# A change to a kernel

A Trainium2 kernel in raw Bass. Each change is traced through the code before it is run; then its result is given, and at the end why.

## The inputs

From the reference program:

~~~python
D_MODEL = 1024
BATCH = 1
SEQ = 512
DEPTH = 2
N_MIXERS = 2
N_DN_LAYERS = (DEPTH + 1) // 2
N_MLA_LAYERS = DEPTH // 2
DN_NK = 8
DN_NV = 16
DN_DK = 128
DN_DV = 128
DN_K_DIM = DN_NK * DN_DK
DN_V_DIM = DN_NV * DN_DV
DN_CONV_CH = 2 * DN_K_DIM + DN_V_DIM
DN_IN = DN_CONV_CH + DN_V_DIM + 4 * DN_NV
DN_CONV_W = 5
DN_CONV_PAD = DN_CONV_W // 2
DN_CHUNK = 64
MLA_H = 8
MLA_NOPE = 128
MLA_ROPE = 64
MLA_V = 128
MLA_QR = 384
MLA_KVR = 256
MLA_IN = MLA_QR + MLA_KVR + MLA_ROPE
MLA_ROPE_THETA = 10000.0
MLA_QBLOCK = 128
N_EXPERTS = 16
N_GROUPS = 4
EXPERTS_PER_GROUP = N_EXPERTS // N_GROUPS
TOP_K = 2
D_FF_EXPERT = 256
DEEPNORM_ALPHA = (2 * DEPTH) ** 0.25
DEEPNORM_BETA = (8 * DEPTH) ** -0.25
LN_EPS = 1e-5
RMS_EPS = 1e-6
kernel_name = "hybrid_deltanet_mla_grouped_moe_deepnorm"
~~~

The reference program's inputs, by name, type and shape:

~~~text
x: float32 [1, 512, 1024]
positions: int32 [1, 512]
dn_w_in: float32 [1, 1024, 6208]
dn_conv_w: float32 [1, 5, 4096]
dn_a_log: float32 [1, 2, 16]
dn_dt_bias: float32 [1, 2, 16]
dn_norm_w: float32 [1, 128]
dn_w_out: float32 [1, 2048, 1024]
mla_w_in: float32 [1, 1024, 704]
mla_q_norm: float32 [1, 384]
mla_w_qb: float32 [1, 384, 1536]
mla_kv_norm: float32 [1, 256]
mla_w_kvb: float32 [1, 256, 2048]
mla_w_out: float32 [1, 1024, 1024]
ln1_g: float32 [2, 1024]
ln1_b: float32 [2, 1024]
ln2_g: float32 [2, 1024]
ln2_b: float32 [2, 1024]
router_w: float32 [1024, 16]
router_bias: float32 [16]
moe_w_gate: float32 [2, 16, 1024, 256]
moe_w_up: float32 [2, 16, 1024, 256]
moe_w_down: float32 [2, 16, 256, 1024]
~~~

## The kernel

This version passes the check below. Parts that the changes do not touch are left out, as marked.

~~~python
from contextlib import ExitStack
import numpy as np
import concourse.bass as bass
from concourse import mybir
ALU = mybir.AluOpType
ACT = mybir.ActivationFunctionType
AX = mybir.AxisListType
F32 = mybir.dt.float32
P = 128
D = 1024
SEQ = 512
TT = SEQ // P
KD = D // P
# ... lines 14 to 16 left out
NK, NV, DH = 8, 16, 128
K_OFF, V_OFF, Z_OFF, BA_OFF = NK * DH, 2 * NK * DH, 2 * NK * DH + NV * DH, 2 * NK * DH + 2 * NV * DH
# ... lines 19 to 21 left out
NL = LEVELS - BASE
NEG_EG, EG, BETA, COEF, EGL, GRAW = range(6)
C_ID, C_ONE, C_TF, C_TB, C_SF, C_SB = (P * n for n in range(6))
C_LEV = 6 * P
C_JLT = C_LEV + NL * P
C_FREQ = C_JLT + 16
C_BELOW = C_FREQ + 32
C_NUM = C_BELOW + 256
C_HALF = C_NUM + 16
C_EPS_K, C_EPS_O, C_EPS_LN, C_ZERO = (C_HALF + 8 * n for n in range(1, 5))
C_ROW = C_HALF + 40
C_BLK = C_ROW + 8 * P
C_UNIT = C_BLK + P
C_SIDE = C_UNIT + 8
# ... lines 36 to 42 stand in the diff
    c[:, C_ID:C_ID + P] = r == q
    c[:, C_ONE:C_ONE + P] = 1.0
    c[:, C_TF:C_TF + P] = r <= q
    c[:, C_TB:C_TB + P] = r >= q
    c[:, C_SF:C_SF + P] = r > q
    c[:, C_SB:C_SB + P] = r < q
    for l in range(BASE, LEVELS):
        b = 1 << l
        at = C_LEV + (l - BASE) * P
        c[:, at:at + P] = (r // (2 * b) == q // (2 * b)) & (r // b != q // b)
    i, j = np.arange(4)[:, None], np.arange(4)[None, :]
    c[:, C_JLT:C_JLT + 16] = (j < i).reshape(1, 16)
    c[:, C_BELOW:C_BELOW + 256] = (np.arange(16)[None, :] < np.arange(16)[:, None]).reshape(1, 256)
    c[:, C_NUM:C_NUM + 16] = np.arange(16)[None]
    for k in range(8):
        c[:, C_ROW + k * P:C_ROW + (k + 1) * P] = r == q // 8 * 8 + k
    c[:, C_BLK:C_BLK + P] = r // 8 == q // 8
    for at, value in ((C_HALF, -0.5), (C_EPS_K, 4.0 * RMS_EPS), (C_EPS_O, DH * RMS_EPS), (C_EPS_LN, LN_EPS), (C_ZERO, 0.0)):
        c[:, at:at + 8] = value
    eight = np.arange(8)[None, :]
    c[:, C_UNIT:C_UNIT + 8] = r % 8 == eight
    c[:, C_SIDE:C_SIDE + 8] = eight > r % 8
# ... lines 65 to 70 stand in the diff
class Uses:
    def __init__(self, names):
        self.at, self.per, self.before, last = {}, {}, {}, {}
        for name, bank in names:
            self.before[name] = last.get(bank)
            last[bank] = name
            self.at[name] = (bank, self.per.get(bank, 0))
            self.per[bank] = self.per.get(bank, 0) + 1
def phase(nc, ctx, prefix="", left=None, behind=()):
    made = []
    def end():
        if left is None:
            nc.clear_and_free_semaphores([*behind, *made])
            nc.all_engine_barrier()
        else:
            left.extend(made)
    def sem(name):
        made.append(nc.alloc_semaphore(name=prefix + name))
        return made[-1]
# ... lines 90 to 119 left out
def rsqrt(nc, t, pool, out, x, eps, added, count):
    row = lambda at: t["const"][:, at:at + out.shape[-1]]
# ... lines 122 to 124 left out
def delta_net(nc, t, dram):
# ... lines 126 to 128 left out
    c, ps, res, xT = t["const"], t["ps"], t["res"], t["xT"]
    ident, ones = c[:, C_ID:C_ID + P], c[:, C_ONE:C_ONE + P]
    tri = [c[:, C_TF:C_TF + P], c[:, C_TB:C_TB + P]]
    after = [c[:, C_SF:C_SF + P], c[:, C_SB:C_SB + P]]
    before = [after[1], after[0]]
    with ExitStack() as ctx:
        def sb(name, shape):
            return ctx.enter_context(nc.sbuf_tensor(name, shape, F32))
        sem = phase(nc, ctx)
        ring = [t["wgu"][:, r].rearrange("p a k f -> p (a k f)") for r in range(RING)]
        wqkv = ring[0].rearrange("p (c k n) -> p c k n", c=4, k=KD)
# ... lines 140 to 143 left out
        wz = t["wd"][:, 0].rearrange("p f n -> p (f n)").rearrange("p (k n) -> p k n", k=KD)
# ... lines 145 to 148 left out
        tap_all = sb("tap_all", [P, TAPS, 4 * NK])
# ... lines 150 to 174 left out
        wba = sb("wba", [P, KD, 4 * NV])
        ba = oT[:, 0, 0:2].rearrange("p a (b g) -> p (a b) g", g=4 * NV)
        cols = tapr[0:4 * KD, 0]
# ... lines 178 to 189 left out
        T_ready, U_ready = sem("T_ready"), sem("U_ready")
        beta_row_ready = sem("beta_row_ready")
        rows_in, R_ready, B_read, block_ready, turned_ready = (sem(n) for n in ("rows_in", "R_ready", "B_read", "block_ready", "turned_ready"))
        taps_kept, taps_ready, conv_ready, th_ready, silu_ready = (sem(n) for n in ("taps_kept", "taps_ready", "conv_ready", "th_ready", "silu_ready"))
        sq_ready, ss_ready, kq_ready, kqT_ready, v_ready = (sem(n) for n in ("sq_ready", "ss_ready", "kq_ready", "kqT_ready", "v_ready"))
        mask_ready = sem("mask_ready")
        xm_ready, W_ready = sem("xm_ready"), sem("W_ready")
        zt_ready, zs_ready = sem("zt_ready"), sem("zs_ready")
        r_ready, vs_ready, vn_ready, S_ready, o_step = (sem(n) for n in ("r_ready", "vs_ready", "vn_ready", "S_ready", "o_step"))
        oq_ready, ba_ready, dve_sums = sem("oq_ready"), sem("ba_ready"), sem("dve_sums")
        osq_ready, oss_ready, og_ready, oT_ready, y_ready = (sem(n) for n in ("osq_ready", "oss_ready", "og_ready", "oT_ready", "y_ready"))
        tap_ready, first_tap_ready, res_scaled = sem("tap_ready"), sem("first_tap_ready"), sem("res_scaled")
        zeroed, zero_filled = sem("zeroed"), sem("zero_filled")
        rs_ready, kq_rs_ready = sem("rs_ready"), sem("kq_rs_ready")
# ... lines 204 to 210 stand in the diff
        def read_of(name, i):
            h = i + 1
            if name[:-1] in ("tr", "proj", "z", "y", "oT", "end"):
                n = int(name[-1])
                if name[:-1] == "tr":
                    return (v_ready, h * 2 + n - 1) if n >= 2 else (kq_ready, h * 2 + 2 - n)
                return {"proj": (conv_ready, h * 4 + n + 1), "z": (zs_ready, i * 2 + n + 1),
                        "y": (y_ready, 1 + (i - 1) * 8 + n + 1), "end": (y_ready, 1 + i * 8 + n + 1), "oT": (oT_ready, 1 + i * 2 + n + 1)}[name[:-1]]
            if name in ("kT", "qT"):
                return kqT_ready, h * 2 + (1 if name == "kT" else 2)
            if name in ("KK", "KQ"):
                return (at_ready if name == "KK" else mask_ready), h * 2 + 2
            if name[0] == "B":
                return B_read, i * 7 + int(name[1]) + 1
# ... lines 225 to 235 left out
        def last_read(b, i):
            if b < 2:
                return (conv_ready, 4) if head_zero(i) else (y_ready, 1 + (i - 1) * 8)
# ... lines 239 to 249 left out
        def merged(which, h, l, tt=None):
            b = 1 << l
            whole = TU[:, which, 0, h]
# ... lines 253 to 267 left out
        def _(sp):
            x_dram = dram["x"][0].rearrange("(t p) n -> p t n", p=P)
            sp.dma_start(ident, dram["const"][:, C_ID:C_ID + P]).then_inc(ident_in, 16)
# ... lines 271 to 273 left out
            sp.dma_start(c[:, C_ONE:C_ROW], dram["const"][:, C_ONE:C_ROW]).then_inc(small_in, 16)
# ... lines 275 to 298 left out
            sp.dma_start(tapr[0:4 * NK, 1], tap_rows[P:5 * 4 * NK]).then_inc(taps_in, 16)
            for d in range(2):
                mask = dram["const"][:, (C_SB, C_SF)[d]:(C_SB, C_SF)[d] + P].rearrange("p (a n) -> p a n", a=1).to_broadcast([P, TT, P])
                sp.dma_start(later[:, d].rearrange("p (t n) -> p t n", t=TT), mask).then_inc(later_in, 16)
            sp.dma_start(c[:, C_ROW:], dram["const"][:, C_ROW:]).then_inc(rows_in, 16)
# ... lines 304 to 313 left out
            with sp.Fori(1, NK - 1) as n:
# ... lines 315 to 317 left out
            load_z(NK - 1, True)
            sp.wait_ge(zero_filled, 32)
            load_rows_of_norm(sp, t, dram, 1)
            for j, (name, layer) in enumerate((("ln1_g", 0), ("ln1_b", 0), ("ln1_g", 1), ("ln1_b", 1))):
                sp.dma_start(cols[j * KD:(j + 1) * KD], dram[name][layer].rearrange("(k p) -> k p", p=P)).then_inc(cols_in, 16)
            sp.wait_ge(conv_ready, NK * 4)
            load_gate_up(sp, t, dram, 0, 0)
            sp.wait_ge(v_ready, NK * 2)
            sp.wait_ge(kq_ready, NK * 2)
            sp.wait_ge(dec_ready, NK * 2)
            load_gate_up(sp, t, dram, 0, 1)
            sp.wait_ge(qkd_ready, NK * 4)
            load_gate_up(sp, t, dram, 0, 2)
            sp.wait_ge(U_ready, NK * 2 * NL)
            load_down(sp, t, dram, 0, 1)
            sp.wait_ge(zs_ready, NK * 2)
            load_down(sp, t, dram, 0, 0)
            sp.wait_ge(o_step, 1 + NK * 8)
# ... lines 336 to 338 left out
        def _(pe):
# ... lines 340 to 361 left out
            for tt in range(TT):
                for k in range(KD):
                    mm = pe.matmul(ps[2][:, tt * 64:(tt + 1) * 64], xT[:, k, tt * P:(tt + 1) * P], wba[:, k], start=k == 0, stop=k == KD - 1)
            mm.then_inc(full[2], 1)
            def project(uses, i, n, ct, part=(0, KD)):
                if part[0] == 0:
# ... lines 368 to 370 left out
                for k in range(*part):
                    mm = pe.matmul(bank[:], wqkv[:, ct, k], xT[:, k], start=k == 0, stop=k == KD - 1)
                if part[1] == KD:
# ... lines 374 to 384 left out
            def turn_taps():
# ... lines 386 to 388 left out
                pe.transpose(ps[2][:, P:5 * 4 * NK], tapr[0:4 * NK, 1], ident[0:4 * NK, 0:4 * NK]).then_inc(full[2], 1)
            for ct in range(4):
# ... lines 391 to 397 left out
                for kk in range(KD):
                    mm = pe.matmul(ps[b][:], wqkv[:, ct, kk], xT[:, kk], start=kk == 0, stop=kk == KD - 1)
# ... lines 400 to 433 left out
            def body(i, uses, with_next):
                fill = []
                def make_z(n, part=(0, KD)):
                    tt = Z_TILES[n]
                    name = f"z{n // 2}"
                    if n % 2 == 0 and part[0] == 0:
                        begin(uses, name, i)
                    bank = ps[uses.at[name][0]]
                    for k in range(*part):
                        mm = pe.matmul(bank[:, (n % 2) * 256:(n % 2) * 256 + 256], xT[:, k, tt * P:(tt + 1) * P], wz[:, k], start=k == 0, stop=k == KD - 1)
                    if n % 2 and part[1] == KD:
                        done(mm, uses, name)
                if with_next:
                    for ct in range(4):
                        for a in range(KD):
# ... lines 449 to 459 left out
                if not with_next:
                    pe.wait_ge(cols_in, 64)
                    pe.wait_ge(*last_read(2, i))
                    pe.matmul(ps[2][:, 0:4 * KD], cols[:], ident[0:4 * KD, 0:4 * KD], start=True, stop=True).then_inc(cols_turned, 1)
# ... lines 464 to 546 left out
                def turn_o():
                    banks = [begin(uses, f"oT{h}", i) for h in range(2)]
                    for n, tiles in enumerate(((1, 2), (0, 3))):
                        pe.wait_ge(og_ready, i * 2 + n + 1)
                        for h in range(2):
                            for tt in tiles:
                                mm = pe.transpose(banks[h][:, tt * P:(tt + 1) * P], zs[:, tt, h], ident)
# ... lines 554 to 559 left out
                            for h in range(2):
                                project_out(uses, "y", i, i - 1, n, h)
                        if n == 3:
                            turn_kq(uses, i, i + 1)
                        if n == 5:
                            scores(uses, i, i + 1)
                    turn_o()
                else:
                    for k in range(KD):
                        mm = pe.matmul(ps[3][:, 0:4 * NE], ones, wba[:, k], start=k == 0, stop=k == KD - 1)
                    mm.then_inc(weights_summed, 1)
                    turn_o()
                    for n in range(8):
                        for h in range(2):
# ... lines 574 to 584 stand in the diff
            turn_kq(FIRST_HEAD, -1, 0)
            scores(FIRST_HEAD, -1, 0)
            body(0, FIRST, True)
            with pe.Fori(1, NK - 1) as i:
                body(i, MAIN, True)
            body(NK - 1, LAST, False)
        @block.scalar
        def _(act):
            def got(uses, name, i):
                b, n = nth(uses, name, i)
                act.wait_ge(full[b], n + 1)
                return ps[b]
            act.sem_inc(oT_ready, 1)
            for n in range(8):
# ... lines 599 to 601 left out
                act.copy(xT[:, half * 4:half * 4 + 4, tt * P:(tt + 1) * P], ps[b][:].rearrange("p (k n) -> p k n", k=4)).then_inc(xT_ready, 1)
            act.wait_ge(full[2], 1)
            act.copy(ba.rearrange("p t g -> p (t g)"), ps[2][:, 0:256]).then_inc(ba_ready, 1)
# ... lines 605 to 632 left out
            def take_gates(n):
# ... lines 634 to 636 left out
                act.copy(gb[:], fields[:, :, :, 2 * n:2 * n + 2] if isinstance(n, int) else fields[:, :, :, bass.ds(2 * n, 2)]).then_inc(gb_ready, 1)
                beta = gt[:, BETA].rearrange("p t (d h) -> p d h t", d=2)
                for d in range(2):
                    ins = act.copy(bc[:, d].rearrange("p (h t) -> p h t", h=2), beta[:, d, 2 * n:2 * n + 2] if isinstance(n, int) else beta[:, d, bass.ds(2 * n, 2)])
# ... lines 641 to 651 left out
            def prepare_late(uses, i, n):
                for ct, name in ((1, "kT"), (0, "qT")):
                    bank = got(uses, name, i)
                    act.copy(kqT[:, ct].rearrange("p t n -> p (t n)"), bank[:]).then_inc(kqT_ready, 1)
            def body(i, uses, with_next):
# ... lines 657 to 660 left out
                for g in range(4):
                    bank = got(uses, f"G{g}", i)
                    act.copy(TU[:, 0, g % 2, g // 2].rearrange("p t n -> p (t n)"), bank[:]).then_inc(turned_ready, 1)
                for l in range(BASE, LEVELS):
                    for h in range(2):
# ... lines 666 to 669 left out
                        act.copy(W[:, h].rearrange("p t (a e b) -> p (t a) e b", e=2, b=1 << l), merged(1, h, l)).then_inc(W_ready, 1)
# ... lines 671 to 685 left out
                for step in range(4):
                    if step == 3:
                        square_o(0)
                    for d in range(2):
# ... lines 690 to 695 left out
                        act.copy(vn[:, d].rearrange("p h n -> p (h n)"), bank[:, 0:2 * P]).then_inc(vn_ready, 1)
# ... lines 697 to 700 left out
                def load_output(half):
                    if not head_zero(i):
                        act.wait_ge(y_ready, 1 + (i - 1) * 8 + 4 + half * 4)
                    at = slice(i * 2, i * 2 + 2) if isinstance(i, int) else bass.ds(i * 2, 2)
                    act.dma_start(wo[:, :, half * 512:(half + 1) * 512], wo_dram[:, at, half * 512:(half + 1) * 512]).then_inc(o_in[half], 16)
                def take_o():
                    for h in range(2):
                        bank = got(uses, f"oT{h}", i)
                        act.wait_ge(y_ready, 1 + i * 8)
# ... lines 710 to 742 left out
            with act.Fori(1, NK - 1) as i:
                body(i, MAIN, True)
            body(NK - 1, LAST, False)
            rows.on_scalar(act)
        @block.gpsimd
        def _(pool):
# ... lines 749 to 753 left out
            def take_taps(n):
# ... lines 755 to 759 left out
                for k in range(2):
                    nc.gpsimd.tensor_copy(taps[:, k:k + 1], tap_all[:, :, at(k * NK + n, 1)].rearrange("p j a -> p a j"))
                nc.gpsimd.tensor_copy(taps[:, 2:4], tap_all[:, :, at(2 * NK + 2 * n, 2)].rearrange("p j a -> p a j")).then_inc(taps_ready, 1)
# ... lines 763 to 791 left out
            with pool.Fori(1, NK - 1) as i:
                body(i, True)
            body(NK - 1, False)
            rows.on_gpsimd(pool)
        @block.vector
        def _(dve):
# ... lines 798 to 806 left out
            for signal in (y_ready, o_step, oss_ready):
# ... lines 808 to 824 left out
            nc.vector.tensor_copy(tap_all[:].rearrange("p j c -> p (j c)"), ps[2][:, 0:5 * 4 * NK]).then_inc(taps_kept, 1)
# ... lines 826 to 902 left out
            def compact(i):
# ... lines 904 to 911 left out
                which = c[:, C_SIDE:C_SIDE + 16].rearrange("p (d k g) -> p d k g", d=2, g=1).to_broadcast([P, 2, 8, 2 * TT])
                step(nc.vector.tensor_tensor(side[:], which, beta, ALU.mult))
# ... lines 914 to 919 left out
            def body(i, uses, with_next, per):
# ... lines 921 to 938 left out
                def add_output(name, n):
# ... lines 940 to 942 left out
                    nc.vector.tensor_tensor(y, y, bank[:], ALU.add).then_inc(y_ready, 1)
                def weight_rows():
                    dve.wait_ge(t["router_in"], 32)
                    dve.wait_ge(cols_turned, 1)
                    w = t["router_w"].rearrange("p k (j e) -> p k j e", j=1).to_broadcast([P, KD, 4, NE])
                    by = ps[2][:, 0:4 * KD].rearrange("p (j k e) -> p k j e", k=KD, e=1).to_broadcast([P, KD, 4, NE])
                    nc.vector.tensor_tensor(weights, w, by, ALU.mult).then_inc(weighted, 1)
                def centre_weights():
                    dve.wait_ge(weights_summed, 1)
                    dve.wait_ge(weighted, 1)
                    for layer in range(2):
                        total = ps[3][:, 32 * layer:32 * layer + NE].rearrange("p (k e) -> p k e", k=1).to_broadcast([P, KD, NE])
                        nc.vector.scalar_tensor_tensor(out=t["route_w"][:, layer], in0=total, scalar=-1.0 / D, in1=weights[:, :, 2 * layer], op0=ALU.mult, op1=ALU.add).then_inc(t["route_ready"], 1)
# ... lines 956 to 961 left out
                def update(which, l, h):
                    bank = got(uses, f"{'YV'[which]}{l}{h}", i)
                    change = bank[:].rearrange("p (a e b) -> p a e b", e=2, b=1 << l)
                    nc.vector.tensor_tensor(merged(which, h, l), merged(which, h, l), change, ALU.subtract).then_inc(U_ready if which else T_ready, 1)
# ... lines 966 to 1063 left out
                else:
# ... lines 1065 to 1067 left out
                    dve.wait_ge(y_ready, 1 + i * 8)
                    for n in range(8):
                        add_output("end", n)
                        if n % 2:
                            dve.wait_ge(y_ready, 1 + i * 8 + n + 1)
# ... lines 1073 to 1086 left out
            with dve.Fori(1, NK - 1) as i:
                body(i, MAIN, True, per)
            body(NK - 1, LAST, False, per)
DN_DVE_STEPS = 4 * 3 + 2
class Steps:
    def __init__(self, dve, link):
        self.dve, self.link, self.k = dve, link, 0
    def __call__(self, ins):
        self.k += 1
        ins.then_inc(self.link, 1)
        self.dve.wait_ge(self.link, self.k)
def row_stats(nc, t, n):
    return nc.vector.bn_stats(t["stats"][:, n // 2, n % 2], t["res"][:, n // 2, (n % 2) * 512:(n % 2 + 1) * 512])
NORMS = (("ln1_g", "ln1_b", 0), ("ln2_g", "ln2_b", 0), ("ln1_g", "ln1_b", 1), ("ln2_g", "ln2_b", 1))
def load_rows_of_norm(sp, t, dram, which):
    gain, bias, layer = NORMS[which]
# ... lines 1103 to 1112 stand in the diff
        for half in range(2):
            row_stats(self.nc, self.t, 2 * tt + half).then_inc(self.stats_ready, 1)
        dve.wait_ge(self.stats_ready, 2 * tt + 2)
        self.nc.vector.bn_aggr(self.mv[:, tt], self.t["stats"][:, tt].rearrange("p h s -> p (h s)")).then_inc(self.spread_ready, 1)
        dve.wait_ge(self.spread_ready, tt + 1)
        self.nc.vector.tensor_scalar(self.neg[:, tt:tt + 1], self.mv[:, tt, 0:1], -1.0, None, ALU.mult).then_inc(self.centred, 1)
    def apply(self, dve, tt, ahead=1):
        rows = self.t["res"][:, tt]
        if tt == 0:
            dve.wait_ge(self.t["gain_in"][self.which], 32)
        ahead = min(ahead, TT - 1 - tt)
        if self.summed:
            dve.wait_ge(self.turned, 2 * tt + 2)
        dve.wait_ge(self.centred, 2 * tt + 1 + ahead)
# ... lines 1127 to 1132 left out
        rsqrt(self.nc, self.t, pool, self.rstd[:, tt:tt + 1], self.mv[:, tt, 1:2], C_EPS_LN, self.rstd_added, tt + 1).then_inc(self.rstd_ready, 1)
    def on_gpsimd(self, pool):
        for tt in range(TT):
            self.root(pool, tt)
    def turn(self, pe, tt):
        ps, ident = self.t["ps"], self.t["const"][:, C_ID:C_ID + P]
        if not self.summed:
            pe.wait_ge(self.normed, tt + 1)
        for half in range(2):
            n, of = 2 * tt + half, len(self.banks)
            if self.summed:
                pe.wait_ge(*self.summed(n))
            if n >= of:
                pe.wait_ge(self.xT_ready, n - of + 1)
# ... lines 1147 to 1161 stand in the diff
            bank = self.t["ps"][self.banks[n % len(self.banks)]]
            act.wait_ge(self.turned, n + 1)
            act.copy(self.t["xT"][:, half * 4:half * 4 + 4, tt * P:(tt + 1) * P], bank[:].rearrange("p (k n) -> p k n", k=4)).then_inc(self.xT_ready, 1)
# ... lines 1165 to 1170 stand in the diff
    def weigh(self, dve):
        raw = self.t["ps"][7][:, 0:TT * NE].rearrange("p (t e) -> p t e", e=NE)
        dve.wait_ge(self.logits, 1)
        self.nc.vector.tensor_tensor(self.t["gate_exp"][:], raw, self.rstd[:].rearrange("p (t a) -> p t a", a=1).to_broadcast([P, TT, NE]), ALU.mult).then_inc(self.weighed, 1)
        dve.wait_ge(self.weighed, 1)
        shift = self.t["route_c"][:, self.which // 2].rearrange("p (a e) -> p a e", a=1).to_broadcast([P, TT, NE])
        self.nc.vector.tensor_tensor(self.t["gate_exp"][:], self.t["gate_exp"][:], shift, ALU.add).then_inc(self.weighed, 1)
def late_rows(t, q):
    return t["late"][:, q * D:(q + 1) * D]
def late_gates(t, q):
    return t["late"][:, LATE * D + q * SEQ:LATE * D + (q + 1) * SEQ]
def returned_rows(t):
    return t["wgu"][:, 0].rearrange("p a k f -> p (a k f)").rearrange("p (t n) -> p t n", t=TT), t["wd"][:, 0:2].rearrange("p r f n -> p (r f) n")
def fetch_rows(nc, t, rows, fetched, k, tt):
    nc.gpsimd.indirect_dma_start(rows[k][:, tt], None, t["slots_y"], bass.IndirectOffsetOnAxis(t["fetch"][:, k, tt:tt + 1], 0),
                                 bounds_check=FETCHED * P).then_inc(fetched[tt], 16)
class Returned:
    def __init__(self, nc, t, sem, layer):
        self.nc, self.t = nc, t
        self.rows, self.fetched = returned_rows(t), t["fetched"][layer]
        self.added, self.combined, self.met = sem("added"), sem("combined"), sem("met")
# ... lines 1192 to 1200 left out
    def combine_all(self, pe, tt):
        for half in range(2):
# ... lines 1203 to 1207 left out
            pe.matmul(bank[:], self.t["const"][:, C_ID:C_ID + P], self.t["res"][:, tt, cols], start=False, stop=True).then_inc(self.combined, 1)
    def meet(self, dve, tt):
        for half in range(2):
            part = self.t["res"][:, tt, half * 512:(half + 1) * 512]
            dve.wait_ge(self.combined, 2 * tt + half + 1)
            self.nc.vector.tensor_tensor(part, part, self.t["ps"][2 * tt + half][:], ALU.add).then_inc(self.met, 1)
# ... lines 1214 to 1222 left out
class LastRows(Arrival):
# ... lines 1224 to 1231 left out
    def apply_sums(self, dve, tt):
        rows, ahead = self.t["res"][:, tt], min(1, TT - 1 - tt)
        if tt == 0:
            dve.wait_ge(self.t["gain_in"][self.which], 32)
# ... lines 1236 to 1238 left out
            ins = self.nc.vector.scalar_tensor_tensor(out=rows[:, cols], in0=self.t["ps"][2 * tt + half][:], scalar=self.neg[:, tt:tt + 1], in1=self.g[:, cols], op0=ALU.add, op1=ALU.mult)
# ... lines 1240 to 1243 left out
def finish(nc, t, dram, out):
    with ExitStack() as ctx:
        def sb(n, shape):
            return ctx.enter_context(nc.sbuf_tensor(f"last_{n}", shape, F32))
        sem = phase(nc, ctx, "last_", behind=t["left"][2])
        rows, back, stored = LastRows(nc, t, sb, sem, 3), Returned(nc, t, sem, 1), sem("stored")
# ... lines 1250 to 1276 left out
NE, FF = 16, 256
# ... lines 1278 to 1304 left out
def mixture(nc, t, dram, which, layer, name):
    c, ps, res, xT = t["const"], t["ps"], t["res"], t["xT"]
    ident = c[:, C_ID:C_ID + P]
    with ExitStack() as ctx:
        def sb(n, shape, dt=F32):
            return ctx.enter_context(nc.sbuf_tensor(f"{name}_{n}", shape, dt))
        wgu, wd = t["wgu"], t["wd"]
        flat_xT = xT[:].rearrange("p k n -> p (k n)")
# ... lines 1313 to 1316 left out
        xgT = sb("xgT", [P, ROW_BUFS, KD, P])
# ... lines 1318 to 1321 left out
        route_and_run(nc, t, dram, which, layer, name, locals())
def route_and_run(nc, t, dram, which, layer, name, m):
    c, ps, res, xT = t["const"], t["ps"], t["res"], t["xT"]
    ident, ones, before = c[:, C_ID:C_ID + P], c[:, C_ONE:C_ONE + P], c[:, C_SB:C_SB + P]
# ... lines 1326 to 1329 left out
    with ExitStack() as ctx:
        def sb(n, shape, dt=F32):
            return ctx.enter_context(nc.sbuf_tensor(f"{name}_{n}", shape, dt))
        sem = phase(nc, ctx, name + "_", left=t["left"][which])
# ... lines 1334 to 1352 left out
        x_block_in, x_rowsT_full, x_rowsT_ready, x_gu_full, x_silu_ready, x_hid_ready, x_hidT_full, x_hidT_ready, x_down_full, x_y_ready = (
            sem(f"x_{n}") for n in ("block_in", "rowsT_full", "rowsT_ready", "gu_full", "silu_ready", "hid_ready", "hidT_full", "hidT_ready", "down_full", "y_ready"))
# ... lines 1355 to 1360 left out
        down_full, y_ready = sem("down_full"), [sem("y_act"), sem("y_dve")]
# ... lines 1362 to 1430 left out
        def _(pe):
# ... lines 1432 to 1442 left out
            def turn_rows(j):
# ... lines 1444 to 1447 left out
                for k in range(KD):
# ... lines 1449 to 1451 left out
            def gate_up(j):
# ... lines 1453 to 1459 left out
                for k in range(KD):
                    for n, e in enumerate(experts_of(j)):
                        seats = slice(n * SEATS, (n + 1) * SEATS)
                        mm = pe.matmul(ps[2][seats].rearrange("p (a f) -> p a f", a=2), xgT[:, j % ROW_BUFS, k, seats], wgu[:, e % RING, :, k], start=k == 0, stop=k == KD - 1)
# ... lines 1464 to 1469 left out
            def down(j):
# ... lines 1471 to 1476 left out
                if j:
                    pe.wait_ge(y_ready[0], j)
                    pe.wait_ge(y_ready[1], j)
# ... lines 1480 to 1490 left out
            def select_rows():
                pe.wait_ge(hot_ready, 2)
                for k in range(KD):
# ... lines 1494 to 1514 left out
            with pe.If(many):
                with pe.Fori(0, EXTRA) as n:
                    pe.wait_ge(x_block_in, (n + 1) * 64)
                    for k in range(KD):
# ... lines 1519 to 1521 left out
                    for k in range(KD):
                        mm = pe.matmul(ps[2][0:CAP].rearrange("p (a f) -> p a f", a=2), xgT[:, 0, k, 0:CAP], wgu[:, SPARE, :, k], start=k == 0, stop=k == KD - 1)
# ... lines 1524 to 1539 left out
                    for part in range(2 * TT):
                        tt, half = part // 2, part % 2
                        if part >= 2:
                            pe.wait_ge(x_met, n * 8 + part)
                        pe.matmul(ps[6 + half][:], xgT[0:CAP, 1, tt], y_rows[0][0:CAP, half * 512:(half + 1) * 512], start=True, stop=True).then_inc(x_combined, 1)
        @block.scalar
        def _(act):
# ... lines 1547 to 1549 left out
            def rowsT(j):
                act.wait_ge(rowsT_full, 2 * j + 1)
                act.copy(xgT[:, j % ROW_BUFS, 0:4].rearrange("p k n -> p (k n)"), ps[0][:]).then_inc(rowsT_ready[0], 1)
# ... lines 1553 to 1557 left out
            def results(j):
# ... lines 1559 to 1562 left out
                act.copy(y_rows[r][:, 0:512], ps[4][:]).then_inc(y_ready[0], 1)
                if j < FETCHED:
                    act.wait_ge(y_ready[0], j + 1)
                    act.wait_ge(y_ready[1], j + 1)
                    act.dma_start(rows_of(slots_y, j), y_rows[r]).then_inc(stored[r], 16)
            def keep_gates(q):
                act.wait_ge(gatesT_full, q + 1)
                act.copy(late_gates(t, q), ps[6 + q][:]).then_inc(gatesT_kept, 1)
            rowsT(0)
            act.wait_ge(rowsT_full, 2)
            act.copy(xgT[:, 0, 4:8].rearrange("p k n -> p (k n)"), ps[1][:]).then_inc(rowsT_ready[1], 1)
# ... lines 1574 to 1598 left out
        def _(dve):
# ... lines 1600 to 1685 left out
            def results(j):
# ... lines 1687 to 1689 left out
                nc.vector.tensor_copy(y_rows[j % ROW_BUFS][:, 512:1024], ps[5][:]).then_inc(y_ready[1], 1)
            def gated_seats(step, seats, n):
                numbers = c[:, C_IOTA:C_IOTA + n].rearrange("p (t n) -> p t n", t=1).to_broadcast([P, TT, n])
# ... lines 1693 to 1724 left out
            with dve.If(many):
                dve.sem_inc(x_met, 1)
                with dve.Fori(0, EXTRA) as n:
# ... lines 1728 to 1749 left out
                    for part in range(2 * TT):
                        tt, half = part // 2, part % 2
                        y = res[:, tt, half * 512:(half + 1) * 512]
                        dve.wait_ge(x_combined, n * 8 + part + 1)
                        nc.vector.tensor_tensor(y, y, ps[6 + half][:], ALU.add).then_inc(x_met, 1)
NH, NOPE, ROPE, QR, KVR = 8, 128, 64, 384, 256
# ... lines 1756 to 1764 left out
def latent_attention(nc, t, dram):
    c, ps, res, xT = t["const"], t["ps"], t["res"], t["xT"]
# ... lines 1767 to 1770 left out
    with ExitStack() as ctx:
        def sb(n, shape, dt=F32):
            return ctx.enter_context(nc.sbuf_tensor(f"mla_{n}", shape, dt))
        sem = phase(nc, ctx, "mla_", left=t["left"][1])
# ... lines 1775 to 1787 left out
        wqr = t["wd"][:, 2].rearrange("p f n -> p (f n)")[:, 0:KQ_ * NH * ROPE].rearrange("p (k n) -> p k n", k=KQ_)
        wq, wkv, wo = sb("wq", [P, KQ_, NOPE]), sb("wkv", [P, KKV, 2 * P]), sb("wo", [P, D])
        qnT, v = sb("qnT", [P, SEQ]), sb("v", [P, TT, P])
        qrT_all, qrT = sb("qrT_all", [P, NH, 2 * P]), sb("qrT", [P, 2, P])
        mx, nb, sums, inv = (sb(n, [P, TT]) for n in ("mx", "nb", "sums", "inv"))
        p = t["wd"][:, 3].rearrange("p f n -> p (f n)").rearrange("p (t n) -> p t n", t=TT)
        pT = t["late"][:, 0:TT * SEQ].rearrange("p (t n) -> p t n", t=TT)
        oT, knT = (t["late"][:, at * SEQ:(at + 1) * SEQ] for at in (TT, TT + 1))
        qr_all = pT.rearrange("p t n -> p (t n)").rearrange("p (h t n) -> p h t n", h=NH, t=TT)
        rts = [p[:, 2 * n:2 * n + 2].rearrange("p t n -> p (t n)").rearrange("p (a h f) -> p a h f", a=4, h=NH) for n in range(2)]
        full = [sem(f"full{b}") for b in range(8)]
        w_loaded, small_in = t["mla_w_loaded"], sem("small_in")
        wq_in, wkv_in, wo_in = sem("wq_in"), sem("wkv_in"), sem("wo_in")
        h_full, h_ready, kv_sq_ready, q_sq_ready, kv_normed, kr_ready, cqT_full, cqT_ready, ckvT_full, ckvT_ready, krT_full, krT_ready = (
            sem(n) for n in ("h_full", "h_ready", "kv_sq_ready", "q_sq_ready", "kv_normed", "kr_ready", "cqT_full", "cqT_ready", "ckvT_full", "ckvT_ready", "krT_full", "krT_ready"))
        ang_ready, trig_ready, link = sem("ang_ready"), sem("trig_ready"), sem("link")
        ss_ready, rs_ready, rs_added = sem("ss_ready"), sem("rs_ready"), sem("rs_added")
        rows_in, back = Arrival(nc, t, sb, sem, 1, banks=(0, 1)), Returned(nc, t, sem, 0)
# ... lines 1806 to 1812 stand in the diff
            if uses is HEAD0:
                return b, k
            k += HEAD0.per.get(b, 0)
            return b, (k if uses is FIRST else k + FIRST.per[b] + (i - 1) * MAIN.per[b])
        def read_of(name, i):
            n = int(name[-1]) if name[-1].isdigit() else 0
            h = i + 1
            if name[0] == "S":
                return p_ready, 4 * i + n + 1
            if name[0] == "T":
                return pT_ready[n % 2], 2 * i + n // 2 + 1
            if name[0] == "y":
                return y_ready, 1 + 8 * (i - 1) + n + 1
            return {"qn": (kv_ready, 3 * h + 1), "kn": (kv_ready, 3 * h + 2), "v": (kv_ready, 3 * h + 3), "pv": (oT_ready, i + 1)}[name]
# ... lines 1827 to 1836 left out
        def _(sp):
# ... lines 1838 to 1850 left out
            def load_output(i):
                if not (isinstance(i, int) and i == 0):
                    sp.wait_ge(y_ready, 1 + 8 * i)
                sp.dma_start(wo[:], o_dram[i * P:(i + 1) * P] if isinstance(i, int) else o_dram[bass.ds(i * P, P)]).then_inc(wo_in, 16)
            for k in range(KQ_):
                sp.dma_start(wqr[:, k].rearrange("p (h n) -> p h n", h=NH), q_dram[:, k].rearrange("p (h n) -> p h n", h=NH)[:, :, NOPE:]).then_inc(wqr_in, 16)
# ... lines 1857 to 1862 left out
            with sp.Fori(1, NH - 1) as i:
# ... lines 1864 to 1869 left out
            load_output(NH - 1)
            sp.wait_ge(kv_ready, 3 * NH)
            load_gate_up(sp, t, dram, 1, RING - 1)
            for n in range(2):
                sp.wait_ge(pT_ready[n], 2 * NH)
            load_down(sp, t, dram, 1, RING - 1)
        @block.tensor
        def _(pe):
# ... lines 1878 to 1894 left out
            for tt in range(TT):
# ... lines 1896 to 1898 left out
                for half in range(2):
                    if half and tt < TT - 1:
                        rows_in.turn(pe, tt + 1)
                    for k in range(KD):
                        mm = pe.matmul(ps[(2 * tt + half + 2) % 8][:, 0:352], xT[:, k, tt * P:(tt + 1) * P], w_in[:, k, half * 352:(half + 1) * 352], start=k == 0, stop=k == KD - 1)
# ... lines 1904 to 1956 left out
            def body(i, uses):
# ... lines 1958 to 1960 left out
                for pair in ((0, 1), (2, 3)):
                    banks = [begin(f"S{n}") for n in pair]
                    for n, bank in zip(pair, banks):
                        pe.matmul(bank[:], qnT[:, n * P:(n + 1) * P], knT[:], start=True, stop=False)
                    for n, bank in zip(pair, banks):
# ... lines 1966 to 2002 left out
            turn_rotary()
            body(0, FIRST)
            with pe.Fori(1, NH - 1) as i:
                body(i, MAIN)
            body(NH - 1, LAST)
            pe.wait_ge(wo_in, NH * 16)
            pe.wait_ge(oT_ready, NH)
            for n in range(8):
                tt, half = n // 2, n % 2
                if n >= 4:
                    pe.wait_ge(y_ready, 1 + 8 * (NH - 1) + n - 3)
                else:
                    pe.wait_ge(pT_ready[n % 2], 2 * NH)
# ... lines 2016 to 2026 stand in the diff
            for tt in range(TT):
                rows_in.root(pool, tt)
            for n, part in enumerate((slice(TT, 2 * TT), slice(0, TT))):
                pool.wait_ge(ss_ready, n + 1)
                rsqrt(nc, t, pool, rs[:, part], ss[:, part], C_ZERO, rs_added, n + 1).then_inc(rs_ready, 1)
            nc.clear_and_free_semaphores(t["left"][0])
            rows.on_gpsimd(pool)
        @block.scalar
        def _(act):
            def square_q(tt):
                act.wait_ge(kv_sq_ready, tt + 1)
                act.activation(junk[:], h[:, tt, 0:QR], ACT.Square, accum_out=ss[:, tt:tt + 1]).then_inc(q_sq_ready, 1)
            def keep_queries(tt):
# ... lines 2040 to 2046 left out
            for tt in range(TT):
# ... lines 2048 to 2054 left out
                for half in range(2):
                    ins = act.copy(h[:, tt, half * 352:(half + 1) * 352], ps[(2 * tt + half + 2) % 8][:, 0:352])
# ... lines 2057 to 2074 left out
            act.copy(krT[:], ps[2][:]).then_inc(krT_ready, 1)
# ... lines 2076 to 2079 left out
            def take(uses, i, names):
                for name in names:
                    out = {"qn": qnT[:], "kn": knT[:], "v": v[:].rearrange("p t n -> p (t n)")}[name]
                    act.copy(out, got(uses, name, i)[:]).then_inc(kv_ready, 1)
            def body(i, uses):
# ... lines 2085 to 2090 left out
                for n in (0, 2):
                    bank = got(uses, f"T{n}", i)
                    act.copy(pT[:, :, n * P:(n + 1) * P], bank[:].rearrange("p (k n) -> p k n", k=TT)).then_inc(pT_ready[0], 1)
                if uses is not LAST:
                    take(uses, i, ("kn",))
                act.copy(oT[:], got(uses, "pv", i)[:]).then_inc(oT_ready, 1)
# ... lines 2097 to 2099 left out
            for b, bank in enumerate(TURN_ROTARY):
                act.wait_ge(qrT_full, b + 1)
                act.copy(qrT_all[:, 2 * b:2 * b + 2].rearrange("p h n -> p (h n)"), ps[bank][:]).then_inc(qrT_kept, 1)
            body(0, FIRST)
            with act.Fori(1, NH - 1) as i:
                body(i, MAIN)
            body(NH - 1, LAST)
            rows.on_scalar(act)
        @block.vector
        def _(dve):
# ... lines 2110 to 2114 left out
            dve.sem_inc(y_ready, 1)
# ... lines 2116 to 2128 left out
            step(nc.vector.tensor_scalar(turns[:], ang[:], float(1 / (2 * np.pi)), big, ALU.mult, ALU.add))
            step(nc.vector.tensor_scalar(turns[:], turns[:], big, None, ALU.subtract))
            for part in TWO_PI:
                step(nc.vector.scalar_tensor_tensor(out=ang[:], in0=turns[:], scalar=-part, in1=ang[:], op0=ALU.mult, op1=ALU.add))
            pi = float(np.nextafter(np.float32(np.pi), np.float32(0)))
            step(nc.vector.tensor_scalar(turns[:], ang[:], float(np.pi / 2), None, ALU.add))
            step(nc.vector.tensor_scalar(rt[:, 0], turns[:], pi, None, ALU.is_gt))
            step(nc.vector.scalar_tensor_tensor(out=turns[:], in0=rt[:, 0], scalar=float(-2 * np.pi), in1=turns[:], op0=ALU.mult, op1=ALU.add))
# ... lines 2137 to 2155 left out
            def add_output(i, n, b):
                y = res[:, n // 2, (n % 2) * 512:(n % 2 + 1) * 512]
                nc.vector.scalar_tensor_tensor(out=y, in0=ps[b][:], scalar=inv[:, n // 2:n // 2 + 1], in1=y, op0=ALU.mult, op1=ALU.add).then_inc(y_ready, 1)
# ... lines 2159 to 2162 left out
            def take_rotary(h):
                dve.wait_ge(qrT_kept, h // 2 + 1 if isinstance(h, int) else NH // 2)
                one = qrT_all[:, h] if isinstance(h, int) else qrT_all[:, bass.ds(h, 1)].rearrange("p a n -> p (a n)")
                nc.vector.tensor_copy(qrT[:].rearrange("p a n -> p (a n)"), one).then_inc(qrT_ready, 1)
            def body(i, uses):
# ... lines 2168 to 2171 left out
                if uses is not FIRST:
                    for n in range(8):
                        got(uses, f"y{n}", i)
                        if n == 0:
                            dve.wait_ge(y_ready, 1 + 8 * (i - 1))
# ... lines 2177 to 2185 left out
            for tt in range(TT):
# ... lines 2187 to 2189 left out
                over_heads = lambda a: a[:, tt:tt + 1].to_broadcast([P, NH, 32])
                rotate(step, qr_all[:, :, tt], ps[ROTARY_BANKS[tt]][:].rearrange("p (h n) -> p h n", h=NH), rts[tt % 2], over_heads(cos), over_heads(sin)).then_inc(qr_ready, 1)
# ... lines 2192 to 2201 left out
            with dve.Fori(1, NH - 1) as i:
                round_(i, MAIN)
            round_(NH - 1, LAST)
            for n in range(8):
                dve.wait_ge(full[n % 4], nth(LAST, f"T{n % 4}", NH - 1)[1] + 2 + n // 4)
                dve.wait_ge(y_ready, 1 + 8 * (NH - 1))
                add_output(NH - 1, n, n % 4)
                if n % 2:
                    dve.wait_ge(y_ready, 1 + 8 * (NH - 1) + n + 1)
# ... lines 2211 to 2215 left out
TWO_PI = (6.28125, 0.0019340515136718750, float(2 * np.pi - 6.28125 - 0.0019340515136718750))
def program(nc, dram, out):
    with ExitStack() as ctx:
        t = {
            "const": ctx.enter_context(nc.sbuf_tensor("masks", [P, C_ALL], F32)),
            "res": ctx.enter_context(nc.sbuf_tensor("res", [P, TT, D], F32)),
            "xT": ctx.enter_context(nc.sbuf_tensor("xT", [P, KD, SEQ], F32)),
            "ps": [ctx.enter_context(nc.psum_tensor(f"bank{b}", [P, 512], F32)) for b in range(8)],
# ... lines 2224 to 2226 left out
            "stats": ctx.enter_context(nc.sbuf_tensor("stats", [P, TT, 2, 6], F32)),
            "mla_w_loaded": ctx.enter_context(nc.semaphore("mla_w_loaded")),
            "gains": ctx.enter_context(nc.sbuf_tensor("gains", [P, 2, 2, D], F32)),
            "route_w": ctx.enter_context(nc.sbuf_tensor("route_w", [P, 2, KD, NE], F32)),
            "route_c": ctx.enter_context(nc.sbuf_tensor("route_c", [P, 2, NE], F32)),
            "route_ready": ctx.enter_context(nc.semaphore("route_ready")),
            "router_b": ctx.enter_context(nc.sbuf_tensor("router_b_sb", [P, NE], F32)),
            "gain_in": [ctx.enter_context(nc.semaphore(f"gain_in_{n}")) for n in range(4)],
            "wgu": ctx.enter_context(nc.sbuf_tensor("wgu", [P, RING, 2, KD, FF], F32)),
            "wd": ctx.enter_context(nc.sbuf_tensor("wd", [P, RING, 2, D], F32)),
            "first_gu": [[ctx.enter_context(nc.semaphore(f"first_gu_{l}{r}")) for r in range(RING)] for l in range(2)],
            "first_d": [[ctx.enter_context(nc.semaphore(f"first_d_{l}{r}")) for r in range(RING)] for l in range(2)],
            "gate_rows": nc.dram_tensor("gate_rows", (2 * NV, SEQ), F32, kind="Internal").ap(),
            "late": ctx.enter_context(nc.sbuf_tensor("late", [P, LATE * (D + SEQ)], F32)),
            "fetch": ctx.enter_context(nc.sbuf_tensor("fetch", [P, 2, TT], mybir.dt.uint32)),
            "fetched": [[ctx.enter_context(nc.semaphore(f"fetched_{l}{n}")) for n in range(TT)] for l in range(2)],
            "place": ctx.enter_context(nc.sbuf_tensor("place", [P, 2, TT], mybir.dt.uint32)),
            "gate2": ctx.enter_context(nc.sbuf_tensor("gate2", [P, 2, TT], F32)),
            "gate_exp": ctx.enter_context(nc.sbuf_tensor("gate_exp", [P, TT, NE], F32)),
            "router_in": ctx.enter_context(nc.semaphore("router_in")),
            "x_in": [ctx.enter_context(nc.semaphore(f"x_in_{n}")) for n in range(TT)],
        }
        t["router_w"] = t["route_w"][:, 0]
        width = QR + KVR + ROPE
        t["mla_w_in"] = t["wgu"][:, 1:3].rearrange("p r a k f -> p (r a k f)")[:, 0:KD * width].rearrange("p (k n) -> p k n", k=KD)
# ... lines 2252 to 2259 left out
def kernel(**inputs):
# ... lines 2261 to 2263 left out
    arrays = {name: np.ascontiguousarray(inputs[name]) for name in _INS}
    arrays["const"] = constants()
# ... lines 2266 to 2269 left out
~~~

## The check

Each version is built for the chip and then run in the instruction-level simulator with its race detector on. The run must end, and the outputs must be finite and agree with the reference within bounds. A version can fail by a data race, a semaphore race, a deadlock, NaN or inf, wrong values, a read of memory that it has not written, or a refusal by the build. The simulator fills memory that was never written with NaN and refuses most reads of bytes that still belong to an earlier tile. The race detector takes semaphore waits and drains, with what follows from them, as order. Queue order serves between TensorE's matmuls and transposes, except in the row-tile case below; on another engine it does not order a compute instruction's write after an earlier compute instruction's read, whatever the distance. It also counts as data races, when nothing orders them, two engines on one PSUM bank and 32-partition quadrant, reads included; two matmuls from different row tiles of one tiling mode into one bank and quadrant; and two Pool instructions in which different Q7 cores both read or both write the same 16 partitions, the cores being counted from each operand's start partition. A wait on an engine's compute instruction covers its earlier compute instructions. Most reads of SBUF or PSUM bytes last written under another tensor's name are refused, padding included.

## Change 1, to the kernel above

~~~diff
--- before.py
+++ after.py
@@ -36,7 +36,8 @@
 C_SEAT = C_SIDE + 16
 CAP = 96
 C_IOTA = C_SEAT + P
-C_ALL = C_IOTA + P
+C_SUM = C_IOTA + P
+C_ALL = C_SUM + 16
 def constants():
     c = np.zeros((P, C_ALL), np.float32)
     r, q = np.arange(P)[:, None], np.arange(P)[None, :]
@@ -65,6 +66,8 @@
     c[:, C_SIDE + 8:C_SIDE + 16] = eight < r % 8
     c[:, C_SEAT:C_SEAT + P] = 1.0 + np.arange(P)[None, :] % CAP
     c[:, C_IOTA:C_IOTA + P] = np.arange(P)[None, :]
+    for g in range(4):
+        c[:, C_SUM:C_SUM + 16] += r == 32 * g + 16 * (g == 3) + np.arange(16)[None, :]
     inv = (1.0 / (10000.0 ** (np.arange(0, 64, 2, dtype=np.float32) / np.float32(64)))).astype(np.float32)
     c[:, C_FREQ:C_FREQ + 32] = inv[None]
     return c
@@ -204,7 +207,7 @@
         rs_added, kq_rs_added = sem("rs_added"), sem("kq_rs_added")
         cols_in, cols_turned, weighted, weights_summed = (sem(n) for n in ("cols_in", "cols_turned", "weighted", "weights_summed"))
         weights = wba[:].rearrange("p k (j e) -> p k j e", e=NE)
-        rows = Arrival(nc, t, sb, sem, 0, summed=lambda n: (y_ready, 1 + 8 * (NK - 1) + n + 1))
+        rows = Arrival(nc, t, sb, sem, 0, summed=lambda n: (y_ready, 1 + 8 * (NK - 1) + n + 1), part_banks=(2, 3))
         zeros = t["gains"][0:CAP, 1, 1]
         earlier = {0: 2, 1: 2, 2: 2, 3: 1, 4: 4, 5: 4, 6: 1, 7: 0}
         base = {b: n + FIRST_HEAD.per.get(b, 0) for b, n in earlier.items()}
@@ -574,11 +577,16 @@
                             project_out(uses, "end", i, i, n, h)
                         if n in (3, 5, 7):
                             rows.turn(pe, n // 2 - 1)
+                        if n == 7:
+                            rows.route_sum(pe, 0)
                         if n in (5, 7):
-                            rows.route(pe, n // 2 - 2)
+                            rows.route_parts(pe, n // 2 - 2)
                     rows.turn(pe, TT - 1)
-                    rows.route(pe, TT - 2)
-                    rows.route(pe, TT - 1)
+                    rows.route_sum(pe, 1)
+                    for tt in (2, 3):
+                        rows.route_parts(pe, tt)
+                    for tt in (2, 3):
+                        rows.route_sum(pe, tt)
             pe.wait_ge(taps_kept, 1)
             pe.wait_ge(dve_sums, 1)
             prepare(FIRST_HEAD, -1, 0)
@@ -1103,10 +1111,12 @@
     sp.dma_start(t["gains"][:, which % 2, 0], dram[gain][layer].partition_broadcast(P)).then_inc(t["gain_in"][which], 16)
     sp.dma_start(t["gains"][:, which % 2, 1], dram[bias][layer].partition_broadcast(P)).then_inc(t["gain_in"][which], 16)
 class Arrival:
-    def __init__(self, nc, t, sb, sem, which, banks=(4, 5, 6), summed=None):
-        self.nc, self.t, self.which, self.banks, self.summed = nc, t, which, banks, summed
+    def __init__(self, nc, t, sb, sem, which, banks=(4, 5, 6), summed=None, part_banks=()):
+        self.nc, self.t, self.which, self.banks, self.summed, self.part_banks = nc, t, which, banks, summed, part_banks
         self.g, self.b = t["gains"][:, which % 2, 0], t["gains"][:, which % 2, 1]
         self.mv, self.rstd, self.neg = sb(f"row_mv{which}", [P, TT, 2]), sb(f"row_rstd{which}", [P, TT]), sb(f"row_neg{which}", [P, TT])
+        if summed:
+            self.parted, self.kept = sem(f"parted{which}"), sem(f"kept{which}")
         self.stats_ready, self.spread_ready, self.rstd_added, self.rstd_ready, self.centred, self.normed, self.turned, self.xT_ready, self.logits, self.weighed = (
             sem(f"{n}{which}") for n in ("stats_ready", "spread_ready", "rstd_added", "rstd_ready", "centred", "normed", "turned", "xT_ready_again", "logits", "weighed"))
     def spread(self, dve, tt):
@@ -1147,15 +1157,28 @@
             for k in range(4):
                 mm = pe.transpose(ps[self.banks[n % of]][:, k * P:(k + 1) * P], self.t["res"][:, tt, (half * 4 + k) * P:(half * 4 + k + 1) * P], ident)
             mm.then_inc(self.turned, 1)
-    def route(self, pe, tt):
+    def part(self, tt):
+        return self.t["ps"][self.part_banks[tt % 2]][:, P:2 * P]
+    def route_parts(self, pe, tt):
         if tt == 0:
             pe.wait_ge(self.t["route_ready"], 3)
+        if tt >= 2:
+            pe.wait_ge(self.kept, tt - 1)
         for k in range(KD):
-            if k % 4 == 0:
+            n = k % 4
+            if n == 0:
                 pe.wait_ge(self.xT_ready, 2 * tt + 1 + k // 4)
-            mm = pe.matmul(self.t["ps"][7][:, tt * NE:(tt + 1) * NE], self.t["xT"][:, k, tt * P:(tt + 1) * P], self.t["route_w"][:, self.which // 2, k], start=k == 0, stop=k == KD - 1)
+            two = self.t["route_w"][:, self.which // 2, k - (n == 3):k - (n == 3) + 2].rearrange("p k e -> p (k e)")
+            mm = pe.matmul(self.part(tt)[32 * n:32 * n + 32], two, self.t["xT"][:, k, tt * P:(tt + 1) * P], start=k < 4, stop=k >= 4)
+        mm.then_inc(self.parted, 1)
+    def route_sum(self, pe, tt):
+        pe.wait_ge(self.kept, tt + 1 if tt < 2 else TT)
+        mm = pe.matmul(self.t["ps"][7][:, tt * NE:(tt + 1) * NE], self.t["xT"][:, 0, tt * P:(tt + 1) * P], self.t["const"][:, C_SUM:C_SUM + 16], start=True, stop=True)
         if tt == TT - 1:
             mm.then_inc(self.logits, 1)
+    def keep(self, act, tt):
+        act.wait_ge(self.parted, tt + 1)
+        act.copy(self.t["xT"][:, 0, tt * P:(tt + 1) * P], self.part(tt)).then_inc(self.kept, 1)
     def take(self, act, tt):
         for half in range(2):
             n = 2 * tt + half
@@ -1165,6 +1188,9 @@
     def on_scalar(self, act):
         for tt in range(TT):
             self.take(act, tt)
+            if tt:
+                self.keep(act, tt - 1)
+        self.keep(act, TT - 1)
         act.wait_ge(self.weighed, 2)
         logits = self.t["gate_exp"][:].rearrange("p t e -> p (t e)")
         act.activation(logits, logits, ACT.Exp, scale=-1.0)
@@ -1806,7 +1832,7 @@
         wqr_in, qr_full, qr_ready, qrT_full, qrT_kept, qrT_ready, kv_ready, nb_ready, p_ready, oT_ready, y_ready = (
             sem(n) for n in ("wqr_in", "qr_full", "qr_ready", "qrT_full", "qrT_kept", "qrT_ready", "kv_ready", "nb_ready", "p_ready", "oT_ready", "y_ready"))
         pT_ready = [sem("pT_ready_act"), sem("pT_ready_dve")]
-        rows = Arrival(nc, t, sb, sem, 2, summed=lambda n: (y_ready, 1 + 8 * (NH - 1) + n + 1))
+        rows = Arrival(nc, t, sb, sem, 2, banks=(4, 5), summed=lambda n: (y_ready, 1 + 8 * (NH - 1) + n + 1), part_banks=(6, 7))
         block = ctx.enter_context(nc.Block())
         def nth(uses, name, i):
             b, k = uses.at[name]
@@ -2016,11 +2042,16 @@
                 pe.matmul(ps[n % 4][:], oT[:, tt * P:(tt + 1) * P], wo[:, half * 512:(half + 1) * 512], start=True, stop=True).then_inc(full[n % 4], 1)
                 if n in (3, 5, 7):
                     rows.turn(pe, n // 2 - 1)
+                if n == 7:
+                    rows.route_sum(pe, 0)
                 if n in (5, 7):
-                    rows.route(pe, n // 2 - 2)
+                    rows.route_parts(pe, n // 2 - 2)
             rows.turn(pe, TT - 1)
-            rows.route(pe, TT - 2)
-            rows.route(pe, TT - 1)
+            rows.route_sum(pe, 1)
+            for tt in (2, 3):
+                rows.route_parts(pe, tt)
+            for tt in (2, 3):
+                rows.route_sum(pe, tt)
         @block.gpsimd
         def _(pool):
             back.fetch(TT - 1)
~~~

### Trace

**Step 1. The hunks in order.**
- Constants: `C_SUM` (16 columns) is appended after `C_IOTA` and `C_ALL` grows by 16, which is 64 bytes a partition in `masks`.
- `constants()`: a 0/1 selector is written at `C_SUM`.
- Delta net: its `Arrival` gets `part_banks=(2, 3)`. The PE tail replaces `route` with `route_parts` and `route_sum`.
- `Arrival.__init__`: new semaphores `parted`, `kept`, only if `summed`.
- `route` becomes `part`, `route_parts`, `route_sum` and `keep`, touching `ps[part_banks]` columns 128:256, `ps[7]` columns 0:64 and `xT[:, 0]`.
- `on_scalar`: `keep` is interleaved with `take`.
- Attention: `banks=(4, 5)`, `part_banks=(6, 7)`, and the same PE tail.

**Step 2. Algebra of the parts.** Is every logit term counted once? For k=0, n=0: `two` is chunks 0:2, 32 stationary columns, output rows 0:32; rows 0:16 are w0·x0 and rows 16:32 are w1·x0, unwanted. For k=3, n=3: the slice is 2:4, output rows 96:128, and the wanted w3·x3 sits in 112:128. For k=7 the slice is 6:8, inside KD=8. For k=6, n=2: 6:8, wanted rows 64:80. Each quadrant gets chunks n and n+4. The selector is `r == 32 * g + 16 * (g == 3) + np.arange(16)`: rows 0:16, 32:48, 64:80, 112:128. These are exactly the wanted rows. Unwanted rows are finite products multiplied by 0. In `route_sum`, the stationary operand is [128, 128 tokens] and the moving one [128, 16], giving [128 tokens, 16] as before.

**Step 3. Accumulation flags.** `start=k < 4, stop=k >= 4` opens four groups in one bank. The Trainium skill's PSUM page says the zero region is the bank times the quadrants written, and that groups in different quadrants are independent. k=1 with start clears only quadrant 1, so k=4 adds to k=0 in quadrant 0. All 128 rows are written, so `part` holds no unwritten row.

**Step 4. Legality.** Output starts are 0, 32, 64 and 96, M=32, K=128, all row tile 0. The TensorE page gives output starts 0/32/64/96 as the column tiles, and different column tiles may share a bank on disjoint partitions. No second row tile appears among these matmuls. The moving size is 128 and output fp32. `keep` is an ACT copy from PSUM to SBUF at fp32. `two` merges adjacent k and e, so it is one contiguous run.

**Step 5. Where the selector comes from.** Who writes `C_SUM` in SBUF? `sp.dma_start(c[:, C_ROW:], dram["const"][:, C_ROW:]).then_inc(rows_in, 16)` runs to the tensor's end, so it includes it. The wait on `rows_in` is in left-out lines, but the same transfer brings `C_ROW` and `C_SIDE`; `compact` reads `C_SIDE` for every head, feeding results that PE must have received long before the tail. `arrays["const"] = constants()` carries the wider array.

**Step 6. Waits, run by hand.** PE: turn0 (n=3), turn1, parts0 (n=5), turn2, sum0, parts1 (n=7), turn3, sum1, parts2, parts3, sum2, sum3. ACT: take0, take1, keep0, take2, keep1, take3, keep2, keep3.
- parts0 needs `xT_ready` 1 then 2: take0.
- turn2 with two banks needs `xT_ready` 3 and 4: take1, which precedes keep0.
- sum0 needs `kept` 1: keep0, which needs `parted` 1 from parts0, already issued.
- parts1 needs `xT_ready` 3, 4. turn3 needs 5, 6: take2, after keep0.
- keep1 needs parts1, issued ahead of turn3. sum1 needs `kept` 2.
- parts2 needs `kept` 1 and `xT_ready` 6; parts3 needs `kept` 2 and `xT_ready` 8, from take3 after keep1.
- sum2 and sum3 need `kept` 4, after parts3. No cycle appears.

`parted` has only PE increments and `kept` only ACT ones, so each value has one source. Turns still depend on DVE only through `y_ready`, and the new PE waits are on ACT, whose takes and keeps need only PE.

**Step 7. Overwriting `xT[:, 0]`.** Could `keep(tt)` destroy chunk 0 before its reader? It waits `parted >= tt + 1`, attached to the k=7 matmul; matmuls finish in program order, so k=0 has read. Other tokens' columns are separate. Could the mixture still need chunk 0? In the summed path `turn` transposes `res` before normalization and `weigh` multiplies by `rstd` afterwards, so these `xT` values are not the normalized rows; `flat_xT` in `mixture` points to scratch use. Its lines are left out, so no fault rests there.

**Step 8. Part-bank reuse.** parts2 overwrites bank 2 (or 6) after `kept` 1, parts3 overwrites 3 (or 7) after `kept` 2. Both are ACT's completed reads.

**Step 9. Attention: bank 7 is both logits and part.** Does PE write it while ACT reads part1? After parts1 PE touches banks 4 and 5 for turn3, then sum1, gated by `kept` 2. For part3 the next write is sum2, gated by `kept` 4. sum0 comes before parts1 in the queue. Start flags of parts clear bits, not data, so logits in columns 0:64 survive in columns apart from 128:256. DVE's `weigh` waits `logits`, downstream of `kept` 4. Bank 6 was earlier first touched by turn1 at n=5; now by parts0 just behind turn1, whose summed waits put it after y adds 0 to 3, downstream of the `oT_ready` and `pT_ready` waits. The adds in flight are on banks 0 to 3.

**Step 10. Delta net: banks 2 and 3.** `weight_rows` reads `ps[2]` and `centre_weights` reads `ps[3]` on DVE. parts0 waits `route_ready` 3, past both layers' increments if the third also comes from this DVE work; its line is unseen. `centre_weights` waits `weighted`, so bank 2's read is covered as well. The remaining question is whether the "end" outputs use banks 2 or 3: at n=5 the adds for end4 and end5 may still be reading. That table is left out. `last_read` ties banks 0 and 1 to `y_ready`, and both `ps[2]` and `ps[3]` are used by hand in this branch outside `begin`, which suggests the outputs stay on 0 and 1. Open, not shown as a fault.

**Step 11. Other users.** `rows_in` and `LastRows` have no `summed`, so they lack `parted`; the printed code does not route them. Two semaphores per phase and 64 bytes are small; the totals cannot be formed.

**Step 12. Weighing.** No printed line yields a failure. The riskiest new access is the `ps[7]` write in `route_sum` beside ACT's read of part1 or part3; it is closed by `pe.wait_ge(self.kept, tt + 1 if tt < 2 else TT)`. The residual risk is a bank conflict from the unseen "end" table. The forecast is a pass.

Verdict before the run: it passes the check (chance of passing: 80 in 100).

### Result

The version passed the check. It also gave the right result on a Trainium2 chip.

## Why change 1 passed

A near version failed with a data race:

~~~text
PsumBankConflict: PSUM bank conflict (core 0): Activation READ(bank7) and the earlier PE WRITE(bank7) both use PSUM bank 7, partitions 0-31, and nothing orders them: the earlier instruction is PE instruction #2449 and engine Activation is only synchronized with PE instructions through #2444.
Prior Instruction I-1887 :  PE Matmult wait:S[xT_ready_again0]>=8 out=[dt.float32@bank7_set+128:[[512, 32], [1, 128]]] in=[dt.float32@xT_set+2432:[[4096, 128], [1, 128]], dt.float32@route_w_set+64:[[256, 128], [1, 32]]] start_tensor_calc=False stop_tensor_calc=True tile_size=(128, 32) tile_position=(0, 0) 
[cut]
~~~

From that version to this one:

~~~diff
--- before.py
+++ after.py
@@ -208,5 +208,5 @@
         cols_in, cols_turned, weighted, weights_summed = (sem(n) for n in ("cols_in", "cols_turned", "weighted", "weights_summed"))
         weights = wba[:].rearrange("p k (j e) -> p k j e", e=NE)
-        rows = Arrival(nc, t, sb, sem, 0, summed=lambda n: (y_ready, 1 + 8 * (NK - 1) + n + 1))
+        rows = Arrival(nc, t, sb, sem, 0, summed=lambda n: (y_ready, 1 + 8 * (NK - 1) + n + 1), part_banks=(2, 3))
         zeros = t["gains"][0:CAP, 1, 1]
         earlier = {0: 2, 1: 2, 2: 2, 3: 1, 4: 4, 5: 4, 6: 1, 7: 0}
@@ -1112,6 +1112,6 @@
     sp.dma_start(t["gains"][:, which % 2, 1], dram[bias][layer].partition_broadcast(P)).then_inc(t["gain_in"][which], 16)
 class Arrival:
-    def __init__(self, nc, t, sb, sem, which, banks=(4, 5, 6), summed=None):
-        self.nc, self.t, self.which, self.banks, self.summed = nc, t, which, banks, summed
+    def __init__(self, nc, t, sb, sem, which, banks=(4, 5, 6), summed=None, part_banks=()):
+        self.nc, self.t, self.which, self.banks, self.summed, self.part_banks = nc, t, which, banks, summed, part_banks
         self.g, self.b = t["gains"][:, which % 2, 0], t["gains"][:, which % 2, 1]
         self.mv, self.rstd, self.neg = sb(f"row_mv{which}", [P, TT, 2]), sb(f"row_rstd{which}", [P, TT]), sb(f"row_neg{which}", [P, TT])
@@ -1159,10 +1159,10 @@
             mm.then_inc(self.turned, 1)
     def part(self, tt):
-        return self.t["ps"][7][:, (1 + tt % 3) * P:(2 + tt % 3) * P]
+        return self.t["ps"][self.part_banks[tt % 2]][:, P:2 * P]
     def route_parts(self, pe, tt):
         if tt == 0:
             pe.wait_ge(self.t["route_ready"], 3)
-        if tt >= 3:
-            pe.wait_ge(self.kept, tt - 2)
+        if tt >= 2:
+            pe.wait_ge(self.kept, tt - 1)
         for k in range(KD):
             n = k % 4
@@ -1173,5 +1173,5 @@
         mm.then_inc(self.parted, 1)
     def route_sum(self, pe, tt):
-        pe.wait_ge(self.kept, tt + 1)
+        pe.wait_ge(self.kept, tt + 1 if tt < 2 else TT)
         mm = pe.matmul(self.t["ps"][7][:, tt * NE:(tt + 1) * NE], self.t["xT"][:, 0, tt * P:(tt + 1) * P], self.t["const"][:, C_SUM:C_SUM + 16], start=True, stop=True)
         if tt == TT - 1:
@@ -1833,5 +1833,5 @@
             sem(n) for n in ("wqr_in", "qr_full", "qr_ready", "qrT_full", "qrT_kept", "qrT_ready", "kv_ready", "nb_ready", "p_ready", "oT_ready", "y_ready"))
         pT_ready = [sem("pT_ready_act"), sem("pT_ready_dve")]
-        rows = Arrival(nc, t, sb, sem, 2, summed=lambda n: (y_ready, 1 + 8 * (NH - 1) + n + 1))
+        rows = Arrival(nc, t, sb, sem, 2, banks=(4, 5), summed=lambda n: (y_ready, 1 + 8 * (NH - 1) + n + 1), part_banks=(6, 7))
         block = ctx.enter_context(nc.Block())
         def nth(uses, name, i):
~~~

The riskiest place is PE writing one part while ACT still copies another out of PSUM. The passing version alternates parts between two banks: `return self.t["ps"][self.part_banks[tt % 2]][:, P:2 * P]`. A bank is refilled only after `pe.wait_ge(self.kept, tt - 1)`: tile 2 waits for the copy of tile 0, tile 3 for that of tile 1. In attention bank 7 also takes the sums, so `pe.wait_ge(self.kept, tt + 1 if tt < 2 else TT)` holds sums 2 and 3 until all four copies are done.

The near version put every part in `ps[7]`, in three column slots of which tile 3 reused tile 0's, and the `kept` wait in tile 3's own `route_parts` was for `kept` 1. The PE write in the message takes its `xT` operand from `xT_set+2432`, which is 4*512 + 3*128: k=4 of tile 3, into bank 7, partitions 0-31. ACT was synchronized through #2444, five before #2449. With one PE instruction per matmul, #2444 is tile 2's last matmul, so the reader is likely `keep` of tile 2.

The deciding rule is per bank and quadrant, not per column. The PSUM page of the Trainium skill and the message both state it. The passing version also gave the right result on a chip. No chip run of the near version is shown.

The trace in hindsight. The forecast was right. Steps 8 and 9 decided it: bank reuse after `kept` 1 and `kept` 2, and bank 7 held back until `kept` 4. Step 12 named that wait. 

Step 10 rested on the left-out table of "end" banks ("suggests the outputs stay on 0 and 1"). Step 5 inferred the `rows_in` wait, and step 7 rested partly on unseen `mixture` lines. The result shows that none of these doubts was a fault: the race detector found no conflict on banks 2 and 3, no unwritten selector was read, and overwriting `xT[:, 0]` left the values right. It does not show which banks "end" uses.

To carry over. When a change splits a PSUM result into parts that another engine copies out, check each later matmul write against every copy still pending on that bank and quadrant, even at disjoint columns. Count the waits for banks that also hold another result.
